# Start of the projection phase: identity matrix built inside the phase, position loads moved to the Activation queue, order of the sync engine's prologue, and a shorter computation of the rope angles

A Trainium2 kernel in raw Bass, reviewed for correctness before it was run.

## The reference

~~~python
import math
import jax, jax.numpy as jnp
from jax import lax
import numpy as np
D_MODEL = 1024
BATCH = 1
SEQ = 2048
DEPTH = 1
CHUNK = 64
ROPE_THETA = 10000.0
A_HEADS = 8
A_KV_HEADS = 2
A_HEAD_DIM = 64
A_WINDOW = 128
A_WINDOW_CHUNKS = A_WINDOW // CHUNK
B_HEADS = 4
B_HEAD_DIM = 64
B_V_DIM = 2 * B_HEAD_DIM
Q_BLOCK = 128
N_GROUPS = 4
EXPERTS_PER_GROUP = 8
N_EXPERTS = N_GROUPS * EXPERTS_PER_GROUP
TOP_K = 2
EXPERT_FF = 512
ALPHA = (2.0 * DEPTH) ** 0.25
BETA = (8.0 * DEPTH) ** -0.25
LN_EPS = 1e-5
RMS_EPS = 1e-5
NEG_INF = -1e30
A_Q_W = A_HEADS * A_HEAD_DIM
A_KV_W = A_KV_HEADS * A_HEAD_DIM
B_QK_W = B_HEADS * 2 * B_HEAD_DIM
B_V_W = B_HEADS * B_V_DIM
GATE_W = 2 * D_MODEL
IN_SIZES = [A_Q_W, A_KV_W, A_KV_W, B_QK_W, B_QK_W, B_V_W, GATE_W]
IN_W = sum(IN_SIZES)
IN_SPLITS = [int(v) for v in np.cumsum(IN_SIZES[:-1])]
kernel_name = 'hybrid_swa_sink_diffattn_hmoe_deepnorm'
def layer_norm(x, g, b):
    xf = x.astype(jnp.float32)
    mu = jnp.mean(xf, -1, keepdims=True)
    var = jnp.mean(jnp.square(xf - mu), -1, keepdims=True)
    y = (xf - mu) * lax.rsqrt(var + LN_EPS) * g.astype(jnp.float32) + b.astype(jnp.float32)
    return y.astype(x.dtype)
def rope_tables(positions, dim):
    inv = 1.0 / (ROPE_THETA ** (jnp.arange(0, dim, 2, dtype=jnp.float32) / dim))
    ang = positions.astype(jnp.float32)[..., None] * inv
    return jnp.cos(ang)[:, :, None, :], jnp.sin(ang)[:, :, None, :]
def apply_rope(x, cos, sin):
    xf = x.astype(jnp.float32)
    x1, x2 = jnp.split(xf, 2, axis=-1)
    return jnp.concatenate([x1 * cos - x2 * sin, x2 * cos + x1 * sin], -1).astype(x.dtype)
def window_chunks(t, n):
    nc = t.shape[1]
    pad = [(0, 0), (0, 0)] + [(0, 0)] * (t.ndim - 2)
    parts = []
    for s in range(n - 1, -1, -1):
        pad[1] = (s, 0)
        parts.append(jnp.pad(t[:, :nc - s], pad))
    return jnp.concatenate(parts, axis=2)
def swa_sink_attention(q, k, v, sinks):
    b, s, _, d = q.shape
    nc = s // CHUNK
    grp = A_HEADS // A_KV_HEADS
    qc = q.reshape(b, nc, CHUNK, A_KV_HEADS, grp, d)
    kb = window_chunks(k.reshape(b, nc, CHUNK, A_KV_HEADS, d), A_WINDOW_CHUNKS)
    vb = window_chunks(v.reshape(b, nc, CHUNK, A_KV_HEADS, d), A_WINDOW_CHUNKS)
    sc = jnp.einsum('bnqkgd,bnjkd->bnkgqj', qc, kb).astype(jnp.float32) * (d ** -0.5)
    shift = A_WINDOW_CHUNKS - 1 - jnp.arange(A_WINDOW_CHUNKS * CHUNK) // CHUNK
    valid = jnp.arange(nc)[:, None] >= shift[None, :]
    sc = jnp.where(valid[None, :, None, None, None, :], sc, NEG_INF)
    sink = sinks.astype(jnp.float32).reshape(1, 1, A_KV_HEADS, grp, 1, 1)
    m = jnp.maximum(jnp.max(sc, -1, keepdims=True), sink)
    e = jnp.exp(sc - m)
    p = e / (jnp.sum(e, -1, keepdims=True) + jnp.exp(sink - m))
    o = jnp.einsum('bnkgqj,bnjkd->bnqkgd', p.astype(v.dtype), vb)
    return o.reshape(b, s, A_HEADS * d)
def diff_attention(q, k, v, lam, subln_g, lambda_init):
    b, s, h, _, d = q.shape
    nb = s // Q_BLOCK
    q_blocks = jnp.moveaxis(q.reshape(b, nb, Q_BLOCK, h, 2, d), 1, 0)
    key_chunk = jnp.arange(s) // CHUNK
    scale = d ** -0.5
    def block(args):
        qb, i = args
        sc = jnp.einsum('bqhmd,bshmd->bhmqs', qb, k).astype(jnp.float32) * scale
        q_chunk = (i * Q_BLOCK + jnp.arange(Q_BLOCK)) // CHUNK
        mask = key_chunk[None, :] <= q_chunk[:, None]
        p = jax.nn.softmax(jnp.where(mask, sc, NEG_INF), axis=-1)
        a = p[:, :, 0] - lam * p[:, :, 1]
        return jnp.einsum('bhqs,bshe->bqhe', a.astype(v.dtype), v)
    o = lax.map(block, (q_blocks, jnp.arange(nb)))
    o = jnp.moveaxis(o, 0, 1).reshape(b, s, h, B_V_DIM)
    of = o.astype(jnp.float32)
    of = of * lax.rsqrt(jnp.mean(jnp.square(of), -1, keepdims=True) + RMS_EPS)
    of = of * subln_g.astype(jnp.float32) * (1.0 - lambda_init)
    return of.astype(v.dtype).reshape(b, s, h * B_V_DIM)
def hierarchical_moe(x, w_group, b_group, w_router, b_router, w_gate_up, w_down):
    b, s, dm = x.shape
    t = b * s
    xt = x.reshape(t, dm)
    glog = (xt @ w_group + b_group).astype(jnp.float32)
    pg = jax.nn.softmax(glog, -1)
    gsel = jnp.argmax(glog, -1)
    pg_sel = jnp.take_along_axis(pg, gsel[:, None], 1)[:, 0]
    elog = (xt @ w_router + b_router).astype(jnp.float32).reshape(t, N_GROUPS, EXPERTS_PER_GROUP)
    elog = jnp.take_along_axis(elog, gsel[:, None, None], 1)[:, 0]
    pe = jax.nn.softmax(elog, -1)
    topv, topi = lax.top_k(pe, TOP_K)
    wts = pg_sel[:, None] * topv / jnp.sum(topv, -1, keepdims=True)
    eid = (gsel[:, None] * EXPERTS_PER_GROUP + topi).reshape(-1)
    order = jnp.argsort(eid)
    tok = order // TOP_K
    sizes = jnp.bincount(eid, length=N_EXPERTS).astype(jnp.int32)
    xs = xt[tok]
    hgu = lax.ragged_dot(xs, w_gate_up, sizes)
    g, u = jnp.split(hgu, 2, axis=-1)
    ys = lax.ragged_dot(jax.nn.silu(g) * u, w_down, sizes)
    ys = ys * wts.reshape(-1)[order][:, None].astype(ys.dtype)
    out = jnp.zeros((t, dm), ys.dtype).at[tok].add(ys)
    return out.reshape(b, s, dm)
def setup_inputs(seed: int = 0) -> dict:
    key = jax.random.key(seed)
    ks = jax.random.split(key, 24)
    L, D = DEPTH, D_MODEL
    f32 = jnp.float32
    nrm = lambda k, shape, std: (jax.random.normal(k, shape, f32) * std)
    x = jax.random.normal(ks[0], (BATCH, SEQ, D), f32)
    offs = jax.random.randint(ks[1], (BATCH, 1), 0, 1024, dtype=jnp.int32)
    positions = (jnp.arange(SEQ, dtype=jnp.int32)[None, :] + offs).astype(jnp.int32)
    return {
        'x': x,
        'positions': positions,
        'w_in': nrm(ks[2], (L, D, IN_W), D ** -0.5),
        'b_gate': nrm(ks[3], (L, GATE_W), 0.02),
        'sinks': nrm(ks[4], (L, A_HEADS), 0.5),
        'lambda_q1': nrm(ks[5], (L, B_HEAD_DIM), 0.1),
        'lambda_k1': nrm(ks[6], (L, B_HEAD_DIM), 0.1),
        'lambda_q2': nrm(ks[7], (L, B_HEAD_DIM), 0.1),
        'lambda_k2': nrm(ks[8], (L, B_HEAD_DIM), 0.1),
        'subln_g': 1.0 + nrm(ks[9], (L, B_V_DIM), 0.02),
        'w_proj_a': nrm(ks[10], (L, A_Q_W, D), BETA * A_Q_W ** -0.5),
        'w_proj_b': nrm(ks[11], (L, B_V_W, D), BETA * B_V_W ** -0.5),
        'w_out': nrm(ks[12], (L, D, D), BETA * D ** -0.5),
        'ln1_g': 1.0 + nrm(ks[13], (L, D), 0.02),
        'ln1_b': nrm(ks[14], (L, D), 0.02),
        'w_group': nrm(ks[15], (L, D, N_GROUPS), D ** -0.5),
        'b_group': nrm(ks[16], (L, N_GROUPS), 0.01),
        'w_router': nrm(ks[17], (L, D, N_EXPERTS), D ** -0.5),
        'b_router': nrm(ks[18], (L, N_EXPERTS), 0.01),
        'w_gate_up': nrm(ks[19], (L, N_EXPERTS, D, 2 * EXPERT_FF), D ** -0.5),
        'w_down': nrm(ks[20], (L, N_EXPERTS, EXPERT_FF, D), BETA * EXPERT_FF ** -0.5),
        'ln2_g': 1.0 + nrm(ks[21], (L, D), 0.02),
        'ln2_b': nrm(ks[22], (L, D), 0.02),
    }
def reference(x, positions, w_in, b_gate, sinks, lambda_q1, lambda_k1, lambda_q2, lambda_k2,
              subln_g, w_proj_a, w_proj_b, w_out, ln1_g, ln1_b, w_group, b_group, w_router,
              b_router, w_gate_up, w_down, ln2_g, ln2_b):
    b, s, _ = x.shape
    cos, sin = rope_tables(positions, A_HEAD_DIM)
    for l in range(DEPTH):
        h = x
        proj = h @ w_in[l]
        aq, ak, av, bq, bk, bv, gpre = jnp.split(proj, IN_SPLITS, axis=-1)
        aq = apply_rope(aq.reshape(b, s, A_HEADS, A_HEAD_DIM), cos, sin)
        ak = apply_rope(ak.reshape(b, s, A_KV_HEADS, A_HEAD_DIM), cos, sin)
        av = av.reshape(b, s, A_KV_HEADS, A_HEAD_DIM)
        oa = swa_sink_attention(aq, ak, av, sinks[l])
        lambda_init = 0.8 - 0.6 * math.exp(-0.3 * l)
        lam = (jnp.exp(jnp.sum(lambda_q1[l].astype(jnp.float32) * lambda_k1[l].astype(jnp.float32)))
               - jnp.exp(jnp.sum(lambda_q2[l].astype(jnp.float32) * lambda_k2[l].astype(jnp.float32)))
               + lambda_init)
        bq = apply_rope(bq.reshape(b, s, 2 * B_HEADS, B_HEAD_DIM), cos, sin).reshape(b, s, B_HEADS, 2, B_HEAD_DIM)
        bk = apply_rope(bk.reshape(b, s, 2 * B_HEADS, B_HEAD_DIM), cos, sin).reshape(b, s, B_HEADS, 2, B_HEAD_DIM)
        bv = bv.reshape(b, s, B_HEADS, B_V_DIM)
        ob = diff_attention(bq, bk, bv, lam, subln_g[l], lambda_init)
        ga, gb = jnp.split(jax.nn.sigmoid(gpre + b_gate[l]), 2, axis=-1)
        mix = (ga * (oa @ w_proj_a[l]) + gb * (ob @ w_proj_b[l])) @ w_out[l]
        x = layer_norm(ALPHA * h + mix, ln1_g[l], ln1_b[l])
        ff = hierarchical_moe(x, w_group[l], b_group[l], w_router[l], b_router[l], w_gate_up[l], w_down[l])
        x = layer_norm(ALPHA * x + ff, ln2_g[l], ln2_b[l])
    return x
_drawn_inputs = setup_inputs
def setup_inputs(seed=0):
    import zlib
    import numpy as np
    out = dict(_drawn_inputs(seed))
    spreads = {}
    factors = {'b_gate': 8.0,
     'sinks': 200.0,
     'lambda_q1': 176.275,
     'lambda_k1': 3.495,
     'lambda_q2': 4.37,
     'lambda_k2': 5.533,
     'subln_g': 20.618,
     'b_group': 22.554,
     'b_router': 15.597,
     'ln2_g': 20.683,
     'ln2_b': 21.381,
     'w_proj_a': 4.61}
    for name, (base, spread) in spreads.items():
        noise = np.random.default_rng([zlib.crc32(name.encode()), seed]).standard_normal(out[name].shape)
        drawn = base * np.exp(spread * noise) if base else spread * noise
        out[name] = __import__('jax').numpy.asarray(drawn.astype(out[name].dtype))
    for name, factor in factors.items():
        out[name] = (out[name] * factor).astype(out[name].dtype)
    return out
~~~

## The kernel before

This version passed the check below.

Parts that the change does not touch are left out, as marked.

~~~python
import math
from contextlib import ExitStack
import numpy as np
import concourse.bass as bass
from concourse import mybir
from concourse.alu_op_type import AluOpType as ALU
F32 = mybir.dt.float32
F32R = mybir.dt.float32r
I32 = mybir.dt.int32
ACT = mybir.ActivationFunctionType
AX = mybir.AxisListType
P = 128
SEQ = 2048
D = 1024
KD = D // P
NT = SEQ // P
CHUNK = 64
HD = 64
HALF = HD // 2
A_HEADS = 8
A_KV = 2
B_HEADS = 4
BV = 128
NG = 4
EPG = 8
NE = NG * EPG
FF = 512
ALPHA = 2.0 ** 0.25
EPS = 1e-5
NEG = -1e30
SCALE = HD ** -0.5
LAM_INIT = 0.8 - 0.6 * math.exp(0.0)
A_Q = A_HEADS * HD
A_K = A_KV * HD
B_QK = B_HEADS * 2 * HD
B_V = B_HEADS * BV
QKV = A_Q + 2 * A_K + 2 * B_QK + B_V
GATE = 2 * D
BANK = 512
GROUPS = [(0, 512, 0), (512, 128, 128), (768, 512, 0), (1280, 512, 0), (1792, 0, 512)]
PIECE0 = [0, 4, 5, 9]
NPIECE = 13
VW = A_K + B_V
MAXT = (2 * SEQ) // P + NE - 1
class Phase:
# ... lines 46 to 53 left out
            self.nc.clear_and_free_semaphores(self.used)
            self.nc.all_engine_barrier()
        return done
    def sb(self, name, shape, dt=F32):
        return self.ctx.enter_context(self.nc.sbuf_tensor(f"{self.name}_{name}", shape, dt))
    def ps(self, name, shape, dt=F32):
        return self.ctx.enter_context(self.nc.psum_tensor(f"{self.name}_{name}", shape, dt))
    def sem(self, name):
        self.used.append(self.nc.alloc_semaphore(f"{self.name}_{name}"))
        return self.used[-1]
    def sems(self, name, n):
        return [self.sem(f"{name}{i}") for i in range(n)]
    def block(self):
        return self.ctx.enter_context(self.nc.Block())
def settled(eng, passed):
    eng.sem_inc(passed, 1)
def f(ap):
    return ap.bitcast(F32)
def constants_phase(nc, ident, identr):
    with Phase(nc, "c") as ph:
        zeroed, made = ph.sem("zeroed"), ph.sem("made")
        block = ph.block()
        @block.gpsimd
        def _(pool):
            nc.gpsimd.memset(ident[:], 0.0).then_inc(zeroed, 1)
            pool.wait_ge(zeroed, 1)
            nc.gpsimd.affine_select(out=ident[:], in_=ident[:], compare_op=ALU.not_equal, fill=1.0, base=0,
                                    pattern=[[-1, P]], channel_multiplier=1).then_inc(made, 1)
            pool.wait_ge(made, 1)
def project_phase(nc, x, w_in, positions, inv_freq, w_hi, w_lo, cos_t, sin_t, nsin_t, ident, xt_hi, xt_lo, qk_hi, qk_lo, v_hi, v_lo):
    HX = D // 2
    QK = 2
    SLOTS = KD // QK
    two_pi = 2.0 * math.pi
    PI_IN = 3.1415925
    c1 = 6.28125
    c2 = float(np.float32(1.934051513671875e-3))
    c3 = float(two_pi - c1 - c2)
    with Phase(nc, "j") as ph:
        x_in = ph.sb("x_in", [P, 2, D])
        xh = ph.sb("xh", [P, 2, D], F32R)
        xl = ph.sb("xl", [P, 2, D], F32R)
        by_cos = ph.sb("by_cos", [P, 2, BANK])
        by_sin = ph.sb("by_sin", [P, 2, BANK])
        turned = ph.sb("turned", [P, 2, BANK])
        staged = ph.sb("staged", [P, 2 * (NPIECE * P + VW)], F32R)
        qkh = staged[:, 0:NPIECE * P].rearrange("p (c n) -> p c n", n=P)
# ... lines 101 to 103 left out
        pos_i = ph.sb("pos_i", [P, NT], I32)
        pos_f = ph.sb("pos_f", [P, NT])
        inv = ph.sb("inv", [P, HALF])
        ang, tmp, red, turns, counted = (buf.rearrange("p (t d) -> p t d", d=HALF) for buf in
                                         (by_cos[:, 0, :], by_cos[:, 1, :], by_sin[:, 0, :], by_sin[:, 1, :], turned[:, 0, :]))
        turns_i = counted.bitcast(I32)
        w_loaded, w_his, w_los = ph.sems("w_loaded", SLOTS), ph.sem("w_his"), ph.sems("w_los", SLOTS)
        tables_in, table_step, angles, tables = ph.sem("tables_in"), ph.sem("table_step"), ph.sems("angles", 2), ph.sem("tables")
        pg = [ph.ps(f"pg{j}", [P, BANK]) for j in range(5)]
        pt = [ph.ps(f"pt{j}", [P, BANK]) for j in range(2)]
        px = ph.ps("px", [P, HX])
        x_loaded = ph.sems("x_loaded", 2)
        x_turned, x_hi, x_lo, x_stored = ph.sem("x_turned"), ph.sem("x_hi"), ph.sem("x_lo"), ph.sems("x_stored", 2)
        product = ph.sems("product", 5)
        v_hi_done, v_lo_done = ph.sem("v_hi_done"), ph.sem("v_lo_done")
        scaled, rotated = ph.sem("scaled"), ph.sem("rotated")
        transposed, qk_hi_done, qk_lo_done = ph.sem("transposed"), ph.sem("qk_hi_done"), ph.sem("qk_lo_done")
        stored = ph.sem("stored")
        block = ph.block()
        ROT = [j for j, g in enumerate(GROUPS) if g[1]]
        VOFF = {1: 0, 4: A_K}
        def part_of(j, q):
            c0, rot, v = GROUPS[j]
            w = rot + v
            raw = f(staged[:, q * QK * BANK:q * QK * BANK + QK * w]).rearrange("p (k n) -> p k n", n=w)
            return slice(q * QK, (q + 1) * QK), slice(c0, c0 + w), raw
        @block.sync
        def _(sp):
            def load(t, u):
                sp.dma_start(x_in[:, u, :], x[0, bass.ts(t, P), :]).then_inc(x_loaded[u], 16)
            def store(t, u):
                sp.wait_ge(x_lo, 2 * t + 3)
                sp.dma_start(xt_hi[bass.ds(t, 1)], f(xh[:, u, :])).then_inc(x_stored[u], 16)
                sp.dma_start(xt_lo[bass.ds(t, 1)], f(xl[:, u, :])).then_inc(x_stored[u], 16)
            def load_w(j, q):
                ks, cs, raw = part_of(j, q)
                if j:
                    sp.wait_ge(w_los[q], j)
                rows = slice(q * QK * P, (q + 1) * QK * P)
                sp.dma_start(raw, w_in[0, rows, cs].rearrange("(k p) n -> p k n", p=P)).then_inc(w_loaded[q], 16)
            for u in range(2):
                sp.sem_inc(x_stored[u], 32)
            with nc.allow_non_contiguous_dma("one position a partition"):
                sp.dma_start(pos_i[:], positions.rearrange("b (t p) -> p (b t)", p=P)).then_inc(tables_in, 16)
            sp.dma_start(inv[:], inv_freq.to_broadcast([P, HALF])).then_inc(tables_in, 16)
            load(0, 0)
            for q in range(SLOTS):
                load_w(0, q)
            load(1, 1)
            for j in range(1, len(GROUPS)):
                for q in range(SLOTS):
                    load_w(j, q)
            with sp.Fori(0, NT // 2 - 1) as i:
                for u in range(2):
                    t = 2 * i + u
                    sp.wait_ge(x_turned, 2 * t + 2)
                    load(t + 2, u)
                    store(t, u)
            store(NT - 2, 0)
            store(NT - 1, 1)
            for u in range(2):
                sp.wait_ge(x_stored[u], 32 * (NT // 2 + 1))
        def over_tiles(eng, tile):
            tile(0, 0, 0, False)
            tile(1, 0, 1, False)
            with eng.Fori(1, NT // 2 - 1) as i:
                for u in range(2):
                    tile(2 * i + u, i, u, False)
            tile(NT - 2, NT // 2 - 1, 0, False)
            tile(NT - 1, NT // 2 - 1, 1, True)
        @block.tensor
        def _(pe):
# ... lines 176 to 218 left out
                    group(t, u, 3)
                    turn(i, u, 0)
                    turn(i, u, 1)
                    group(t, u, 4)
                    turn(i, u, 2)
                    turn(i, u, 3)
                else:
                    group(t, u, 0)
                    group(t, u, 1)
                    next_x(0)
                    group(t, u, 2)
                    turn(i, u, 0)
                    group(t, u, 3)
                    next_x(1)
                    turn(i, u, 1)
                    turn(i, u, 2)
                    group(t, u, 4)
                    turn(i, u, 3)
            turn_x(0, 0, 0, 0)
            turn_x(0, 0, 0, 1)
            over_tiles(pe, tile)
        @block.gpsimd
        def _(pool):
            pool.sem_inc(rotated, 2)
            def add(t, r):
                n, w = 4 * t + r, GROUPS[ROT[r]][1]
                pool.wait_ge(scaled, n + 5)
                pool.wait_ge(transposed, n + 1)
                nc.gpsimd.tensor_tensor(turned[:, r % 2, 0:w], by_cos[:, r % 2, 0:w], by_sin[:, r % 2, 0:w],
                                        ALU.add).then_inc(rotated, 1)
            for r in range(4):
                add(0, r)
            with pool.Fori(1, NT) as t:
                for r in range(4):
                    add(t, r)
        @block.scalar
        def _(act):
            act.sem_inc(stored, 64)
            def high_w(j):
                for q in range(SLOTS):
                    ks, cs, raw = part_of(j, q)
                    act.wait_ge(w_loaded[q], 16 * (j + 1))
                    nc.scalar.activation(w_hi[:, ks, cs], raw, ACT.Copy).then_inc(w_his, 1)
            def high_x(t, k, u, half):
                act.wait_ge(x_turned, 2 * t + half + 1)
                if half == 0:
                    act.wait_ge(x_stored[u], 32 * (k + 1))
                nc.scalar.activation(xh[:, u, half * HX:(half + 1) * HX], px[:], ACT.Copy).then_inc(x_hi, 1)
            def tile(t, i, u, last):
# ... lines 268 to 288 left out
                    act.wait_ge(scaled, ROT.index(1) + 5)
                v_part(1)
                if not first:
                    next_x(0)
                pieces(0)
                if not first:
                    next_x(1)
                pieces(1)
                pieces(2)
                v_part(4)
                pieces(3)
                act.wait_ge(v_lo_done, 2 * t + 4)
                act.wait_ge(qk_lo_done, 4 * t + 6)
                cols = bass.ts(t, P)
                act.dma_start(qk_hi[:, :, cols].rearrange("c p n -> p c n"), f(qkh[:])).then_inc(stored, 16)
                act.dma_start(qk_lo[:, :, cols].rearrange("c p n -> p c n"), f(qkl[:])).then_inc(stored, 16)
                act.dma_start(v_hi[bass.ds(t, 1)].rearrange("a p n -> p (a n)"), f(vh[:])).then_inc(stored, 16)
                act.dma_start(v_lo[bass.ds(t, 1)].rearrange("a p n -> p (a n)"), f(vl[:])).then_inc(stored, 16)
            high_x(0, 0, 0, 0)
            high_x(0, 0, 0, 1)
            high_w(0)
            high_w(1)
            high_w(2)
            for n, (table, reduced) in enumerate(((sin_t, red), (cos_t, turns))):
                act.wait_ge(angles[n], 1)
                nc.scalar.activation(table[:], reduced, ACT.Sin).then_inc(tables, 1)
            act.wait_ge(tables, 2)
            nc.scalar.activation(nsin_t[:], sin_t[:], ACT.Copy, scale=-1.0).then_inc(tables, 1)
            over_tiles(act, tile)
            act.wait_ge(stored, 64 * (NT + 1))
        @block.vector
        def _(dve):
            dve.sem_inc(scaled, 4)
            dve.sem_inc(v_lo_done, 2)
            dve.sem_inc(qk_lo_done, 2)
            dve.sem_inc(x_lo, 1)
            def low_x(t, u, half):
                dve.wait_ge(x_hi, 2 * t + half + 1)
                at = slice(half * HX, (half + 1) * HX)
                nc.vector.tensor_tensor(xl[:, u, at], px[:], f(xh[:, u, at]), ALU.subtract).then_inc(x_lo, 1)
            def low_w(j):
                for q in range(SLOTS):
                    ks, cs, raw = part_of(j, q)
# ... lines 332 to 338 left out
            def tile(t, i, u, last):
                first = isinstance(t, int) and t == 0
                def next_x(half):
                    if not last:
                        low_x(t + 1, 1 - u, half)
                def rotate(r):
                    j = ROT[r]
                    w, b = GROUPS[j][1], r % 2
# ... lines 347 to 360 left out
                    last.then_inc(scaled, 1)
                def low_v(j):
                    _, rot, v = GROUPS[j]
                    dve.wait_ge(v_hi_done, 2 * t + (1 if j == 1 else 2))
                    at = slice(VOFF[j], VOFF[j] + v)
                    nc.vector.tensor_tensor(vl[:, at], pg[j][:, rot:rot + v], f(vh[:, at]), ALU.subtract).then_inc(v_lo_done, 1)
                def low(r):
                    w = GROUPS[ROT[r]][1]
                    dve.wait_ge(qk_hi_done, 4 * t + r + 1)
                    at = slice(PIECE0[r], PIECE0[r] + w // P)
                    nc.vector.tensor_tensor(qkl[:, at, :].rearrange("p c n -> p (c n)"), pt[r % 2][:, 0:w],
                                            f(qkh[:, at, :]).rearrange("p c n -> p (c n)"), ALU.subtract).then_inc(qk_lo_done, 1)
                dve.wait_ge(stored, 64 * (t + 1))
                if first:
                    low_w(2)
                if first:
                    dve.wait_ge(tables, 3)
                rotate(0)
                rotate(1)
                if first:
                    next_x(0)
                    low_w(3)
                    rotate(2)
                    next_x(1)
                    low_w(4)
                    rotate(3)
                    low_v(1)
                    low(0)
                else:
                    low_v(1)
                    next_x(0)
                    rotate(2)
                    low(0)
                    rotate(3)
                    next_x(1)
                low(1)
                low(2)
                low_v(4)
                low(3)
            dve.wait_ge(tables_in, 32)
            link(nc.vector.tensor_copy(pos_f[:], pos_i[:]))
            link(nc.vector.tensor_tensor(ang, pos_f[:].unsqueeze(2).to_broadcast([P, NT, HALF]),
                                         inv[:].unsqueeze(1).to_broadcast([P, NT, HALF]), ALU.mult))
            for n, out in enumerate((red, turns)):
                link(nc.vector.tensor_scalar(out, ang, 1.0 / two_pi, 0.25 * n, ALU.mult, ALU.add))
                link(nc.vector.tensor_copy(turns_i, out))
                link(nc.vector.tensor_copy(out, turns_i))
                link(nc.vector.scalar_tensor_tensor(tmp, out, -c1, ang, ALU.mult, ALU.add))
                link(nc.vector.scalar_tensor_tensor(tmp, out, -c2, tmp, ALU.mult, ALU.add))
                link(nc.vector.scalar_tensor_tensor(tmp, out, -c3, tmp, ALU.mult, ALU.add))
                link(nc.vector.tensor_scalar(tmp, tmp, 0.5 * math.pi * n, None, ALU.add))
                link(nc.vector.tensor_scalar(out, tmp, math.pi, -two_pi, ALU.is_gt, ALU.mult))
                link(nc.vector.tensor_tensor(tmp, tmp, out, ALU.add))
                link(nc.vector.tensor_scalar(out, tmp, -math.pi, two_pi, ALU.is_lt, ALU.mult))
                link(nc.vector.tensor_tensor(tmp, tmp, out, ALU.add))
                link(nc.vector.tensor_scalar(tmp, tmp, PI_IN, None, ALU.min))
                nc.vector.tensor_scalar(out, tmp, -PI_IN, None, ALU.max).then_inc(angles[n], 1)
                if n == 0:
                    low_x(0, 0, 0)
                    low_x(0, 0, 1)
                    low_w(0)
                    low_w(1)
            over_tiles(dve, tile)
def window_attention_phase(nc, sinks, ident, qk_hi, qk_lo, v_hi, v_lo, oa, w_slices, w_hi, w_lo):
    assert len(w_slices) == NT
    W = CHUNK + P
    GH = A_HEADS // A_KV
    assert A_KV == 2
    UNITS = A_KV * NT
    PAIRS = GH // 2
    M = W + P
    with Phase(nc, "a") as ph:
        qs = ph.sb("qs", [P, 2, A_HEADS, 2 * P], F32R)
        kh = ph.sb("kh", [P, 2, A_KV, CHUNK + 2 * P], F32R)
        kl = ph.sb("kl", [P, 2, A_KV, CHUNK + 2 * P], F32R)
        vz = ph.sb("vz", [P, 2, 2, 2, 2, A_KV, HD], F32R)
        vc = ph.sb("vc", [P, 2, 2, 2, A_KV, HD], F32R)
        pr = ph.sb("pr", [P, A_KV, PAIRS, 2 * W])
        tph = ph.sb("tph", [P, A_KV, PAIRS, P], F32R)
        tpl = ph.sb("tpl", [P, A_KV, PAIRS, P], F32R)
# ... lines 441 to 477 left out
        def _(sp):
# ... lines 479 to 510 left out
            first_qk(sp, 0, qk_hi)
            sp.dma_start(sink[:], sinks.rearrange("a (g h) -> a g h", g=A_KV).to_broadcast([P, A_KV, GH])).then_inc(sink_in, 16)
            load_qk(0, 1, 1, qk_second)
            sp.wait_ge(v_zeroed, 1)
# ... lines 515 to 529 left out
        def _(pool):
# ... lines 531 to 540 left out
            nc.gpsimd.memset(mask_f[0:1, P + M + P:P + M + W], NEG).then_inc(mask_step, 1)
            def low_w(n):
                pool.wait_ge(w_his, n + 1)
                nc.gpsimd.tensor_tensor(w_lo[:, n, :], raw[:, n % 2, :], f(w_hi[:, n, :]), ALU.subtract).then_inc(w_los, 1)
# ... lines 545 to 649 left out
        def _(dve):
# ... lines 651 to 653 left out
            def maxima(n):
                g = n % 2
                dve.wait_ge(scores, n + 1)
                nc.vector.tensor_reduce(mx[:, g, :].rearrange("p (a b) -> p a b", b=2),
                                        bank[g][:, :, 0:2 * W].rearrange("p a (b w) -> p a b w", b=2),
                                        axis=AX.X, op=ALU.max).then_inc(maxed, 1)
                dve.wait_ge(maxed, 3 * n + 1)
                nc.vector.scalar_tensor_tensor(m[:, g, :], mx[:, g, :], SCALE, sink[:, g, :], ALU.mult, ALU.max).then_inc(maxed, 1)
                dve.wait_ge(maxed, 3 * n + 2)
                nc.vector.tensor_tensor(diff[:, g, :], sink[:, g, :], m[:, g, :], ALU.subtract)
                nc.vector.tensor_scalar(nb[:, g, :], m[:, g, :], -1.0, None, ALU.mult).then_inc(maxed, 1)
            def scale(n):
                g = n % 2
# ... lines 667 to 669 left out
                nc.vector.tensor_tensor(parts[:, g].rearrange("p h s d -> p h (s d)"), po[g][:].rearrange("p h s d -> p h (s d)"),
                                        inv[:, g, :].unsqueeze(2).to_broadcast([P, GH, 2 * HD]), ALU.mult).then_inc(scaled, 1)
            def invert(n):
                g = n % 2
                dve.wait_ge(exped, n + 1)
                nc.vector.tensor_tensor(den[:, g, :], sums[:, g, :], se[:, g, :], ALU.add).then_inc(summed, 1)
                dve.wait_ge(summed, 2 * n + 1)
                nc.vector.reciprocal(inv[:, g, :], den[:, g, :]).then_inc(summed, 1)
            def lows(n):
                g = n % 2
# ... lines 680 to 698 left out
def diff_attention_phase(nc, w_in, b_gate, xt_hi, xt_lo, gates, lambdas, ident, qk_hi, qk_lo, v_hi, v_lo, ob):
    MAPS = 2
    NQ = SEQ // P
    NCH = SEQ // BANK
    AHEAD = 3
    groups = [(i * P + P + BANK - 1) // BANK for i in range(NQ)]
    before = [sum(groups[:i]) for i in range(NQ + 1)]
    GB = before[NQ]
    SB = MAPS * GB
# ... lines 708 to 723 left out
    PASSES = 3 * KD
    cols = [keys(*step).stop - keys(*step).start for step in steps]
    def width(made):
        return sum(keys(i, g).stop - keys(i, g).start for _, i, g in made)
    FIRST = 1
# ... lines 729 to 744 left out
    RAW = 4
# ... lines 746 to 750 left out
    with Phase(nc, "b") as ph:
# ... lines 752 to 795 left out
        def _(sp):
# ... lines 797 to 826 left out
            def load_bias(h):
                if h >= 2:
                    sp.wait_ge(g_biased, NT * (h - 1))
                sp.dma_start(g_bias[:, h % 2, :], b_gate[:, h * BANK:(h + 1) * BANK].to_broadcast([P, BANK])).then_inc(g_bias_in[h % 2], 16)
            load_q(0, 0)
            load_k(0, 0)
            for n, lam in enumerate(lambdas):
                sp.dma_start(lam_in[:, n, :], lam.to_broadcast([P, HD])).then_inc(lam_loaded, 16)
            load_v(0, 0)
            for k in range(RAW):
# ... lines 837 to 981 left out
        def _(act):
# ... lines 983 to 993 left out
            def finish(h, i):
# ... lines 995 to 997 left out
                if k >= 2:
                    act.wait_ge(added, k - 1)
                nc.scalar.activation(parts[:, i % 2].rearrange("p s d -> p (s d)"), po[:], ACT.Copy, scale=inv[:, i % (AHEAD + 1), 0:1]).then_inc(scaled, 1)
            def high_w(h, k):
                if h and k < KD - 1:
# ... lines 1003 to 1041 left out
        def _(dve):
# ... lines 1043 to 1050 left out
            dve.wait_ge(lam_step, 3)
            nc.vector.tensor_scalar(neg_lam[:], neg_lam[:], -LAM_INIT, None, ALU.add).then_inc(lam_step, 1)
            dve.wait_ge(lam_step, 4)
            def copies(h, i, g):
# ... lines 1055 to 1064 left out
            def bias(h, i):
                u = i % (AHEAD + 1)
                dve.wait_ge(maxed, NQ * h + i + 1)
                nc.vector.tensor_scalar(nb[:, u, :], mall[:, u, :], -SCALE, None, ALU.mult).then_inc(biased, 1)
            def invert(h, i):
                u, k = i % (AHEAD + 1), NQ * h + i
                dve.wait_ge(exped, MAPS * (k + 1))
                if k > AHEAD:
                    dve.wait_ge(scaled, k - AHEAD)
                nc.vector.reciprocal(inv[:, u, :], sums[:, u, :]).then_inc(inverted, 1)
            def weigh(h, i):
                u, k = i % (AHEAD + 1), NQ * h + i
# ... lines 1077 to 1086 left out
            def low(h, i, g):
# ... lines 1088 to 1091 left out
                nc.vector.tensor_tensor(tl[:, n % 2, 0:ks.stop - ks.start], pt[n % 2][:, 0:ks.stop - ks.start],
                                        f(th[:, n % 2, 0:ks.stop - ks.start]), ALU.subtract).then_inc(t_lo, 1)
            def low_w(h, k):
                dve.wait_ge(g_w_hi, KD * h + k + 1)
                nc.vector.tensor_tensor(g_wl[:, k, :], g_raw[:, k % RAW, :], f(g_wh[:, k, :]), ALU.subtract).then_inc(g_w_lo, 1)
# ... lines 1097 to 1145 left out
def merge_phase(nc, ident, w_hi, w_lo, oa, ob, gates, x, subln_g, ln_g, ln_b, x1, acc, w_group, b_group, w_router, b_router, lg):
    KA, KB = A_Q // P, B_V // P
    NL = NG + NE
    B = BANK // P
    NBATCH = NT // B
    FROM_DRAM = NT - 2
    with Phase(nc, "m") as ph:
# ... lines 1153 to 1205 left out
        def _(sp):
# ... lines 1207 to 1223 left out
            load_o(0, 0)
            sp.dma_start(sg[:], subln_g.to_broadcast([P, BV])).then_inc(sg_in, 16)
            load_g(0, 0)
            load_o(1, 1)
# ... lines 1228 to 1230 left out
            for src, dst in ((ln_g, gam), (ln_b, bet)):
                sp.dma_start(dst[:], src.to_broadcast([P, D])).then_inc(vec_in, 16)
            with nc.allow_non_contiguous_dma("short rows of the router's weights"):
                sp.dma_start(wr[:, :, 0:NG], w_group[0].rearrange("(k p) n -> p k n", p=P)).then_inc(wr_in, 16)
                sp.dma_start(wr[:, :, NG:], w_router[0].rearrange("(k p) n -> p k n", p=P)).then_inc(wr_in, 16)
            sp.dma_start(br[:, 0:NG], b_group.to_broadcast([P, NG])).then_inc(wr_in, 16)
            sp.dma_start(br[:, NG:], b_router.to_broadcast([P, NE])).then_inc(wr_in, 16)
            over_steps(sp, step)
# ... lines 1239 to 1263 left out
        def _(pe):
            def turn(src, done, ks=range(KD)):
                for k in ks:
                    last = nc.tensor.transpose(pt[:, k * P:(k + 1) * P], src[:, k * P:(k + 1) * P], ident[:])
                last.then_inc(done, 1)
            def part(out, hi, lo, ks, w0, first, end):
                for k in ks:
                    for j in range(D // BANK):
# ... lines 1272 to 1430 left out
        def _(pool):
# ... lines 1432 to 1434 left out
            for half in range(2):
                pool.wait_ge(fold_step, half + 1)
                nc.gpsimd.affine_select(out=fold[:], in_=fold[:], compare_op=ALU.not_equal, fill=1.0, base=-half * NL,
                                        pattern=[[-1, NL]], channel_multiplier=1).then_inc(fold_step, 1)
            pool.wait_ge(vec_in, 32)
            def step(t, k, u):
# ... lines 1441 to 1450 left out
        def _(dve):
            dve.wait_ge(sg_in, 16)
            nc.vector.tensor_scalar(sg[:], sg[:], 1.0 - LAM_INIT, None, ALU.mult).then_inc(vec_step, 1)
            dve.wait_ge(vec_step, 3)
            def heads(ap):
                return ap.rearrange("p (h d) -> p h d", h=B_HEADS)
            def rms(t, k, u):
# ... lines 1458 to 1467 left out
                dve.wait_ge(rms_step, 3 * t + 2)
                nc.vector.tensor_tensor(heads(b), heads(b), ri[:].unsqueeze(2).to_broadcast([P, B_HEADS, BV]), ALU.mult).then_inc(rms_step, 1)
                dve.wait_ge(rms_step, 3 * t + 3)
                nc.vector.tensor_tensor(heads(b), heads(b), sg[:].unsqueeze(1).to_broadcast([P, B_HEADS, BV]), ALU.mult).then_inc(normed, 1)
            def low_ab(t):
                dve.wait_ge(ab_hi, t + 1)
# ... lines 1474 to 1502 left out
            def read_logits(i):
                dve.wait_ge(folded, i + 1)
                nc.vector.tensor_tensor(lg[:, B * i:B * (i + 1), :], pl, br[:].unsqueeze(1).to_broadcast([P, B, NL]), ALU.add).then_inc(logits, 1)
            def step(t, k, u):
                if is_tile(t - 1):
# ... lines 1508 to 1536 left out
def route_phase(nc, lg, bounds, idx, weight, x1_pad, raw, load_raw):
    SLOTS = MAXT + 1
    with Phase(nc, "r") as ph:
# ... lines 1540 to 1574 left out
        QUARTERS = [(c, slice(n * NT // 2, (n + 1) * NT // 2)) for c in range(2) for n in range(2)]
        @block.sync
        def _(sp):
            for n in range(raw.shape[1]):
                load_raw(sp, raw, 0, n).then_inc(raw_in, 16)
            sp.wait_ge(consts, 10)
            sp.dma_start(x1_pad, zero[:]).then_inc(zeroed, 16)
            sp.wait_ge(raw_in, 16 * raw.shape[1])
            sp.wait_ge(zeroed, 16)
        @block.gpsimd
        def _(pool):
            nc.gpsimd.iota(desc_i[:], [[-1, EPG]], base=EPG, channel_multiplier=0).then_inc(desc_made, 1)
            nc.gpsimd.memset(ones[:], 1.0).then_inc(consts, 1)
            nc.gpsimd.memset(tri[:], 0.0).then_inc(consts, 1)
            pool.wait_ge(consts, 2)
            nc.gpsimd.affine_select(out=tri[:], in_=tri[:], compare_op=ALU.is_ge, fill=-1.0, base=-1,
                                    pattern=[[1, P]], channel_multiplier=-1).then_inc(consts, 1)
            nc.gpsimd.memset(same[:], 1.0).then_inc(consts, 1)
            pool.wait_ge(consts, 4)
            nc.gpsimd.memset(same[:, :, 0], 0.0).then_inc(consts, 1)
            nc.gpsimd.iota(count_i[:], [[1, P]], base=0, channel_multiplier=0).then_inc(consts, 1)
            nc.gpsimd.iota(token_i[:], [[P, NT]], base=1, channel_multiplier=1).then_inc(consts, 1)
            nc.gpsimd.iota(lane_i[:], [[0, 1]], base=0, channel_multiplier=1).then_inc(consts, 1)
            nc.gpsimd.memset(ones32[:], 1.0).then_inc(consts, 1)
            nc.gpsimd.memset(zero[:], 0.0).then_inc(consts, 1)
# ... lines 1600 to 1629 left out
        def _(dve):
# ... lines 1631 to 1696 left out
            for c in range(2):
                tt(here[:, c], count_f[:, 0:SLOTS].unsqueeze(1).to_broadcast([P, NT, SLOTS]),
                   slot_tile[:, c, :].unsqueeze(2).to_broadcast([P, NT, SLOTS]), ALU.is_equal).then_inc(in_tile, 1)
            dve.wait_ge(placed, 1)
            for c, ts_of in QUARTERS:
# ... lines 1702 to 1709 left out
            nc.vector.tensor_copy(weight[:], table[:, SLOTS:2 * SLOTS]).then_inc(found, 1)
            ts(token[:], table[:, 0:SLOTS], -1.0, None, ALU.add).then_inc(found, 1)
            ts(empty[:], table[:, 0:SLOTS], 0.0, None, ALU.is_equal).then_inc(found, 1)
            dve.wait_ge(found, 1)
            tt(weight[:], weight[:], table[:, 2 * SLOTS:], ALU.add)
            dve.wait_ge(found, 3)
            nc.vector.scalar_tensor_tensor(idx[:], empty[:], spare_lane[:], token[:], ALU.mult, ALU.add)
def expert_phase(nc, ident, x1, idx, weight, bounds, raw, load_raw, acc):
    EARLY = 4
    LATE_X = 6
    TURN_AT = 3 * KD // 4
    KF = FF // P
    NS = KD + KF
    PIECES = 2
    HP = FF // PIECES
    HX = D // 2
    with Phase(nc, "e") as ph:
# ... lines 1727 to 1767 left out
        def _(pool):
# ... lines 1769 to 1775 left out
            def add_rows(g):
# ... lines 1777 to 1781 left out
                pool.indirect_dma_start(out=acc, out_offset=bass.IndirectOffsetOnAxis(ap=idx_out[:, 0:1], axis=0),
                                        in_=yo[:], in_offset=None, compute_op=ALU.add).then_inc(added, 16)
            def expert(e, first):
                b0, b1 = (0, tiles(pool, e)[1]) if first else tiles(pool, e, least=1)
                pool.wait_ge(x_turned, 2 * b0 + 2)
# ... lines 1787 to 1795 left out
            gather(0)
            nc.gpsimd.memset(yo[:], 0.0).then_inc(zeroed, 1)
            pool.wait_ge(zeroed, 1)
            settled(pool, passed)
            pool.dma_start(acc[SEQ:, :], yo[:]).then_inc(added, 16)
# ... lines 1801 to 1866 left out
        def _(act):
# ... lines 1868 to 1877 left out
            def high_x(g, half):
                act.wait_ge(x_turned, 2 * g + half + 1)
                nc.scalar.activation(xh[:, half * HX:(half + 1) * HX], px[:, half * HX:(half + 1) * HX], ACT.Copy).then_inc(x_hi, 1)
            def tile(g, early_of=None):
                def silu(p):
                    act.wait_ge(gu_done, PIECES * g + p + 2)
# ... lines 1884 to 1923 left out
        def _(dve):
            dve.sem_inc(x_lo, 2)
            def low(e, s):
                dve.wait_ge(w_hi, NS * e + s + 1)
                nc.vector.tensor_tensor(wl[:, slot(e, s), :], raw[:, s:s + 1, :], f(wh[:, slot(e, s), :]), ALU.subtract).then_inc(w_lo, 1)
            def low_x(g, half):
                dve.wait_ge(x_hi, 2 * g + half + 1)
                at = slice(half * HX, (half + 1) * HX)
                nc.vector.tensor_tensor(xl[:, at], px[:, at], f(xh[:, at]), ALU.subtract).then_inc(x_lo, 1)
            def tile(g, early_of=None):
                def multiply(p):
                    dve.wait_ge(silu_done, PIECES * g + p + 1)
# ... lines 1936 to 1969 left out
def final_phase(nc, acc, ln_g, ln_b, out):
    NB = NT
    with Phase(nc, "o") as ph:
# ... lines 1973 to 1983 left out
        def _(sp):
# ... lines 1985 to 1991 left out
            for src, dst in ((ln_g, gam), (ln_b, bet)):
                sp.dma_start(dst[:], src.to_broadcast([P, D])).then_inc(vec_in, 16)
            for t in range(2, NT):
                load(t)
# ... lines 1996 to 2020 left out
        def _(dve):
            nc.vector.memset(eps[:], EPS / (ALPHA * ALPHA)).then_inc(eps_set, 1)
            def average(t):
                dve.wait_ge(summed, t + 1)
                nc.vector.tensor_scalar(off[:, t:t + 1], total[:, t:t + 1], -1.0 / D, None, ALU.mult).then_inc(averaged, 1)
            def scale(t):
                zb = z[:, t, :]
# ... lines 2028 to 2034 left out
                dve.wait_ge(inverted, t + 1)
                dve.wait_ge(times, t + 1)
                nc.vector.scalar_tensor_tensor(zb, zb, rs[:, t:t + 1], bet[:], ALU.mult, ALU.add).then_inc(finished, 1)
            average(0)
            for t in range(NT):
                if t + 1 < NT:
                    average(t + 1)
                scale(t)
                shift(t)
def program(nc, a, out, phases=99):
    def dram(name, shape):
        return nc.dram_tensor(name, shape, F32, kind="Internal").ap()
    xt_hi, xt_lo = dram("xt_hi", (NT, P, D)), dram("xt_lo", (NT, P, D))
    qk_hi, qk_lo = dram("qk_hi", (NPIECE, P, SEQ)), dram("qk_lo", (NPIECE, P, SEQ))
    v_hi, v_lo = dram("v_hi", (NT, P, VW)), dram("v_lo", (NT, P, VW))
    gates = dram("gates", (SEQ, GATE))
    with ExitStack() as ctx:
        ident = ctx.enter_context(nc.sbuf_tensor("ident", [P, P], F32))
        constants_phase(nc, ident, None)
        with Phase(nc, "qkv") as ph:
            w_hi = ph.sb("w_hi", [P, KD, QKV], F32R)
            w_lo = ph.sb("w_lo", [P, KD, QKV], F32R)
            cos_t, sin_t, nsin_t = (ph.sb(n, [P, NT, HALF]) for n in ("cos", "sin", "nsin"))
            project_phase(nc, a["x"], a["w_in"], a["positions"], a["inv_freq"], w_hi, w_lo, cos_t, sin_t, nsin_t, ident, xt_hi, xt_lo, qk_hi, qk_lo, v_hi, v_lo)
        ob = dram("ob", (SEQ, B_V))
        diff_attention_phase(nc, a["w_in"], a["b_gate"], xt_hi, xt_lo, gates, [a["lambda_q1"], a["lambda_k1"], a["lambda_q2"], a["lambda_k2"]], ident, qk_hi, qk_lo, v_hi, v_lo, ob)
        oa = dram("oa", (SEQ, A_Q))
        x1, acc = dram("x1", (SEQ + P, D)), dram("acc", (SEQ + P, D))
        lg = ctx.enter_context(nc.sbuf_tensor("lg", [P, NT, NG + NE], F32))
        w_slices = [(a[w], k) for w in ("w_proj_a", "w_proj_b", "w_out") for k in range(a[w].shape[1] // P)]
        with Phase(nc, "mw") as ph:
            w_hi = ph.sb("w_hi", [P, len(w_slices), D], F32R)
            w_lo = ph.sb("w_lo", [P, len(w_slices), D], F32R)
            window_attention_phase(nc, a["sinks"], ident, qk_hi, qk_lo, v_hi, v_lo, oa, w_slices, w_hi, w_lo)
            merge_phase(nc, ident, w_hi, w_lo, oa, ob, gates, a["x"], a["subln_g"], a["ln1_g"], a["ln1_b"], x1, acc,
                        a["w_group"], a["b_group"], a["w_router"], a["b_router"], lg)
        bounds = ctx.enter_context(nc.sbuf_tensor("bounds", [P, NE + 1], I32))
        idx = ctx.enter_context(nc.sbuf_tensor("idx", [P, MAXT + 1], I32))
        weight = ctx.enter_context(nc.sbuf_tensor("weight", [P, MAXT + 1], F32))
# ... lines 2074 to 2084 left out
_INS = ["x", "positions", "w_in", "b_gate", "sinks", "lambda_q1", "lambda_k1", "lambda_q2", "lambda_k2", "subln_g",
        "w_proj_a", "w_proj_b", "w_out", "ln1_g", "ln1_b", "w_group", "b_group", "w_router", "b_router", "w_gate_up",
        "w_down", "ln2_g", "ln2_b"]
def kernel(**inputs):
# ... lines 2089 to 2093 left out
    aps = {name: nc.dram_tensor(name, v.shape, mybir.dt.from_np(v.dtype), kind="ExternalInput").ap()
           for name, v in arrays.items()}
    out = nc.dram_tensor("out", (1, SEQ, D), F32, kind="ExternalOutput").ap()
# ... lines 2097 to 2100 left out
~~~

## The change

The change shortens the start of the projection phase. The identity matrix is built by GpSimd inside this phase rather than in a phase of its own, so that phase's barriers go away. The sync engine begins at once with the first x tile and the weights, while the Activation queue loads positions and inverse frequencies. The cosine argument is derived from the reduced sine angle as pi/2 - |angle|, replacing a second range reduction, and the Vector engine's splits of x and w are interleaved with the remaining angle steps.

~~~diff
--- before.py
+++ after.py
@@ -68,19 +68,8 @@
 def settled(eng, passed):
     eng.sem_inc(passed, 1)
 def f(ap):
     return ap.bitcast(F32)
-def constants_phase(nc, ident, identr):
-    with Phase(nc, "c") as ph:
-        zeroed, made = ph.sem("zeroed"), ph.sem("made")
-        block = ph.block()
-        @block.gpsimd
-        def _(pool):
-            nc.gpsimd.memset(ident[:], 0.0).then_inc(zeroed, 1)
-            pool.wait_ge(zeroed, 1)
-            nc.gpsimd.affine_select(out=ident[:], in_=ident[:], compare_op=ALU.not_equal, fill=1.0, base=0,
-                                    pattern=[[-1, P]], channel_multiplier=1).then_inc(made, 1)
-            pool.wait_ge(made, 1)
 def project_phase(nc, x, w_in, positions, inv_freq, w_hi, w_lo, cos_t, sin_t, nsin_t, ident, xt_hi, xt_lo, qk_hi, qk_lo, v_hi, v_lo):
     HX = D // 2
     QK = 2
     SLOTS = KD // QK
@@ -118,8 +107,9 @@
         v_hi_done, v_lo_done = ph.sem("v_hi_done"), ph.sem("v_lo_done")
         scaled, rotated = ph.sem("scaled"), ph.sem("rotated")
         transposed, qk_hi_done, qk_lo_done = ph.sem("transposed"), ph.sem("qk_hi_done"), ph.sem("qk_lo_done")
         stored = ph.sem("stored")
+        ident_zeroed, ident_made = ph.sem("ident_zeroed"), ph.sem("ident_made")
         block = ph.block()
         ROT = [j for j, g in enumerate(GROUPS) if g[1]]
         VOFF = {1: 0, 4: A_K}
         def part_of(j, q):
@@ -140,20 +130,17 @@
                 if j:
                     sp.wait_ge(w_los[q], j)
                 rows = slice(q * QK * P, (q + 1) * QK * P)
                 sp.dma_start(raw, w_in[0, rows, cs].rearrange("(k p) n -> p k n", p=P)).then_inc(w_loaded[q], 16)
-            for u in range(2):
-                sp.sem_inc(x_stored[u], 32)
-            with nc.allow_non_contiguous_dma("one position a partition"):
-                sp.dma_start(pos_i[:], positions.rearrange("b (t p) -> p (b t)", p=P)).then_inc(tables_in, 16)
-            sp.dma_start(inv[:], inv_freq.to_broadcast([P, HALF])).then_inc(tables_in, 16)
             load(0, 0)
             for q in range(SLOTS):
                 load_w(0, q)
             load(1, 1)
             for j in range(1, len(GROUPS)):
                 for q in range(SLOTS):
                     load_w(j, q)
+            for u in range(2):
+                sp.sem_inc(x_stored[u], 32)
             with sp.Fori(0, NT // 2 - 1) as i:
                 for u in range(2):
                     t = 2 * i + u
                     sp.wait_ge(x_turned, 2 * t + 2)
@@ -233,13 +220,18 @@
                     turn(i, u, 1)
                     turn(i, u, 2)
                     group(t, u, 4)
                     turn(i, u, 3)
+            pe.wait_ge(ident_made, 1)
             turn_x(0, 0, 0, 0)
             turn_x(0, 0, 0, 1)
             over_tiles(pe, tile)
         @block.gpsimd
         def _(pool):
+            nc.gpsimd.memset(ident[:], 0.0).then_inc(ident_zeroed, 1)
+            pool.wait_ge(ident_zeroed, 1)
+            nc.gpsimd.affine_select(out=ident[:], in_=ident[:], compare_op=ALU.not_equal, fill=1.0, base=0,
+                                    pattern=[[-1, P]], channel_multiplier=1).then_inc(ident_made, 1)
             pool.sem_inc(rotated, 2)
             def add(t, r):
                 n, w = 4 * t + r, GROUPS[ROT[r]][1]
                 pool.wait_ge(scaled, n + 5)
@@ -303,8 +295,11 @@
                 act.dma_start(qk_hi[:, :, cols].rearrange("c p n -> p c n"), f(qkh[:])).then_inc(stored, 16)
                 act.dma_start(qk_lo[:, :, cols].rearrange("c p n -> p c n"), f(qkl[:])).then_inc(stored, 16)
                 act.dma_start(v_hi[bass.ds(t, 1)].rearrange("a p n -> p (a n)"), f(vh[:])).then_inc(stored, 16)
                 act.dma_start(v_lo[bass.ds(t, 1)].rearrange("a p n -> p (a n)"), f(vl[:])).then_inc(stored, 16)
+            with nc.allow_non_contiguous_dma("one position a partition"):
+                act.dma_start(pos_i[:], positions.rearrange("b (t p) -> p (b t)", p=P)).then_inc(tables_in, 16)
+            act.dma_start(inv[:], inv_freq.to_broadcast([P, HALF])).then_inc(tables_in, 16)
             high_x(0, 0, 0, 0)
             high_x(0, 0, 0, 1)
             high_w(0)
             high_w(1)
@@ -375,12 +370,13 @@
                     low_w(2)
                 if first:
                     dve.wait_ge(tables, 3)
                 rotate(0)
-                rotate(1)
                 if first:
                     next_x(0)
                     low_w(3)
+                rotate(1)
+                if first:
                     rotate(2)
                     next_x(1)
                     low_w(4)
                     rotate(3)
@@ -400,27 +396,26 @@
             dve.wait_ge(tables_in, 32)
             link(nc.vector.tensor_copy(pos_f[:], pos_i[:]))
             link(nc.vector.tensor_tensor(ang, pos_f[:].unsqueeze(2).to_broadcast([P, NT, HALF]),
                                          inv[:].unsqueeze(1).to_broadcast([P, NT, HALF]), ALU.mult))
-            for n, out in enumerate((red, turns)):
-                link(nc.vector.tensor_scalar(out, ang, 1.0 / two_pi, 0.25 * n, ALU.mult, ALU.add))
-                link(nc.vector.tensor_copy(turns_i, out))
-                link(nc.vector.tensor_copy(out, turns_i))
-                link(nc.vector.scalar_tensor_tensor(tmp, out, -c1, ang, ALU.mult, ALU.add))
-                link(nc.vector.scalar_tensor_tensor(tmp, out, -c2, tmp, ALU.mult, ALU.add))
-                link(nc.vector.scalar_tensor_tensor(tmp, out, -c3, tmp, ALU.mult, ALU.add))
-                link(nc.vector.tensor_scalar(tmp, tmp, 0.5 * math.pi * n, None, ALU.add))
-                link(nc.vector.tensor_scalar(out, tmp, math.pi, -two_pi, ALU.is_gt, ALU.mult))
-                link(nc.vector.tensor_tensor(tmp, tmp, out, ALU.add))
-                link(nc.vector.tensor_scalar(out, tmp, -math.pi, two_pi, ALU.is_lt, ALU.mult))
-                link(nc.vector.tensor_tensor(tmp, tmp, out, ALU.add))
-                link(nc.vector.tensor_scalar(tmp, tmp, PI_IN, None, ALU.min))
-                nc.vector.tensor_scalar(out, tmp, -PI_IN, None, ALU.max).then_inc(angles[n], 1)
-                if n == 0:
-                    low_x(0, 0, 0)
-                    low_x(0, 0, 1)
-                    low_w(0)
-                    low_w(1)
+            link(nc.vector.tensor_scalar(red, ang, 1.0 / two_pi, 0.0, ALU.mult, ALU.add))
+            link(nc.vector.tensor_copy(turns_i, red))
+            link(nc.vector.tensor_copy(red, turns_i))
+            low_x(0, 0, 0)
+            link(nc.vector.scalar_tensor_tensor(tmp, red, -c1, ang, ALU.mult, ALU.add))
+            link(nc.vector.scalar_tensor_tensor(tmp, red, -c2, tmp, ALU.mult, ALU.add))
+            link(nc.vector.scalar_tensor_tensor(tmp, red, -c3, tmp, ALU.mult, ALU.add))
+            low_x(0, 0, 1)
+            low_w(0)
+            link(nc.vector.tensor_scalar(red, tmp, math.pi, -two_pi, ALU.is_gt, ALU.mult))
+            link(nc.vector.tensor_tensor(tmp, tmp, red, ALU.add))
+            link(nc.vector.tensor_scalar(red, tmp, -math.pi, two_pi, ALU.is_lt, ALU.mult))
+            link(nc.vector.tensor_tensor(tmp, tmp, red, ALU.add))
+            nc.vector.tensor_scalar(red, tmp, PI_IN, -PI_IN, ALU.min, ALU.max).then_inc(angles[0], 1)
+            dve.wait_ge(angles[0], 1)
+            link(nc.vector.scalar_tensor_tensor(turns, red, -1.0, red, ALU.mult, ALU.min))
+            nc.vector.tensor_scalar(turns, turns, 0.5 * math.pi, None, ALU.add).then_inc(angles[1], 1)
+            low_w(1)
             over_tiles(dve, tile)
 def window_attention_phase(nc, sinks, ident, qk_hi, qk_lo, v_hi, v_lo, oa, w_slices, w_hi, w_lo):
     assert len(w_slices) == NT
     W = CHUNK + P
@@ -2049,9 +2044,8 @@
     v_hi, v_lo = dram("v_hi", (NT, P, VW)), dram("v_lo", (NT, P, VW))
     gates = dram("gates", (SEQ, GATE))
     with ExitStack() as ctx:
         ident = ctx.enter_context(nc.sbuf_tensor("ident", [P, P], F32))
-        constants_phase(nc, ident, None)
         with Phase(nc, "qkv") as ph:
             w_hi = ph.sb("w_hi", [P, KD, QKV], F32R)
             w_lo = ph.sb("w_lo", [P, KD, QKV], F32R)
             cos_t, sin_t, nsin_t = (ph.sb(n, [P, NT, HALF]) for n in ("cos", "sin", "nsin"))
~~~

## The check

The check is the build for the chip, then a run in the instruction-level simulator with its race detector on. The run must end, and the outputs must be finite and agree with the reference within bounds. The ways it can end:

A. it passes
B. a data race: two accesses to the same memory (SBUF, PSUM or DRAM) that nothing orders, a PSUM bank conflict among them
C. a semaphore race: a wait that different increments can meet, or an increment or clear that is not ordered with a wait and can change what the wait sees
D. deadlock or hang: instructions wait on each other for ever, whether the build finds the cycle, the simulator stops, or the run times out
E. NaN or inf turns up in an output or on the way
F. wrong values: finite, but they differ from the reference by more than the check allows
G. a read of memory that was never written or still holds another tile's data, or an access out of bounds
H. the build refuses the kernel: no space, an operand or instruction that the hardware rules do not allow, or a check of the builder such as low-precision accumulation
I. the chip stops the program with an error

## The review, before the run

**Least trusted place: the sync prologue and `x_stored`.** The pair `sp.sem_inc(x_stored[u], 32)` was the first thing SP did. It now stands after the whole loop `for j in range(1, len(GROUPS))` of `load_w(j, q)`.

- Who waits on it: `high_x(t, k, u, half)` on ScalarE has, for `half == 0`, `act.wait_ge(x_stored[u], 32 * (k + 1))`. The first call is `high_x(0, 0, 0, 0)`, so it needs `x_stored[0] >= 32`.
- Who else can raise it: only the two DMAs of `store`, which SP issues inside and after its `Fori`. Those come later still, so only the `sem_inc` can supply the first 32.
- What SP must pass first: `load_w(1, 0)` runs `sp.wait_ge(w_los[0], 1)`. That guards the reuse of the raw region in `staged` and is met by the Vector engine's `low_w(0)`.
- What `low_w(0)` needs: it follows `low_x(0, 0, 0)` in the Vector stream, which does `dve.wait_ge(x_hi, 1)`. `x_hi` is incremented only by ScalarE's `high_x`, whose first call is the one that waits. `low_w(0)` also subtracts `w_hi`, which `high_w(0)` writes after both `high_x` calls in the ScalarE stream.

With numbers: SP issues `load(0, 0)`, four `load_w(0, q)` and `load(1, 1)`, then stops at `w_los[0] >= 1` with the value 0. PE transposes x and raises `x_turned` to 1; the second half can go no further than `px` allows. ScalarE passes `x_turned >= 1` and stops at `x_stored[0] >= 32` with the value 0. The Vector engine does five angle steps and stops at `x_hi >= 1` with the value 0.

The cycle is SP → Vector → ScalarE → SP. Each engine's stream is in order, so the later `sem_inc` cannot overtake the wait. The bodies of `low_w` and `link` are partly elided. However, the visible pre-increments on the Vector engine are only `scaled`, `v_lo_done`, `qk_lo_done` and `x_lo`, and the `if j:` guard shows that `w_los` starts at zero.

Moving only the `x_stored[0]` credit would not suffice. `load_w(4, q)` needs `low_w(3)`, which follows `next_x(0)` in tile 0, and that needs `high_x(1, 0, 1, 0)` and `x_stored[1] >= 32`.

**Identity matrix.** The memset is ordered before the select by `ident_zeroed`. PE does `pe.wait_ge(ident_made, 1)` before its first `turn_x`. Later phases come after the phase-end barrier. Safe.

**Position loads.** The two DMAs on the Activation queue add 16 each to `tables_in`. The reader waits for 32, which is the full sum, so sharing one semaphore is sound. Neither needs `x_stored`. Safe.

**Angle numerics.** `red` is clamped to ±3.1415925. `turns = min(-red, red) + pi/2` lies in about [-pi/2, pi/2], and sin of it is cos(red). Both `angles[0]` and `angles[1]` reach 1, matching the two ScalarE waits. The added `dve.wait_ge(angles[0], 1)` orders `red` before its reuse. Safe.

**Buffers.** `turns_i` aliases `turned[:, 0, :]`. GpSimd writes that only after `scaled >= 5`, which follows the tables in the Vector stream. `tmp` and `turns` alias `by_cos` and `by_sin`, which are next written by `rotate` after `tables >= 3`. Safe.

**Moved `rotate(1)`.** The order of increments on `scaled` is unchanged. ScalarE's `scaled >= 6` in the first tile now depends on `next_x(0)` and `low_w(3)` coming first. The elided ScalarE lines must place their counterparts ahead of that wait. This is a second doubt of the same kind, but it is reached only after the cycle above.

**Build.** Operand shapes and operators are ordinary, the non-contiguous load keeps its permission, and two semaphores replace two. No refusal is expected, and no race occurs in the few instructions that run before the stall.

Chances: A 2%, B 1%, C 1%, D 93%, E 0.5%, F 1%, G 0.5%, H 1%, I 0%.

Forecast: D

## The result

The version deadlocked.

~~~text
DeadlockException: Deadlock detected!
simulate(): machine quiescent with 29 timeline(s) still parked — deadlock:
  core 0 I-1215: parked on SemWait { wait: SyncWait { sync_type: semaphore, id: 128, ant_name: Some("j_scaled"), wait_mode: sem_ge_imm, wait_value: Some(5), wait_reg: None }, receive_overhead_ns: 8 }
  core 0 I-1270: parked on SemWait { wait: SyncWait { sync_type: semaphore, id: 119, ant_name: Some("j_x_stored0"), wait_mode: sem_ge_imm, wait_value: Some(32), wait_reg: None }, receive_overhead_ns: 8 }
  core 0 I-1272: parked on DeviceAcquire { device: Engine { engine: Activation, component: WAIT_STAGE }, role: OTHER, parts: DeviceParts { mask: 65535, mode: 0 } }
  core 0 I-1274: parked on DeviceAcquire { device: Engine { engine: Activation, component: WAIT_STAGE }, role: OTHER, parts: DeviceParts { mask: 65535, mode: 0 } }
  core 0 I-1276: parked on DeviceAcquire { device: Engine { engine: Activation, component: WAIT_STAGE }, role: OTHER, parts: DeviceParts { mask: 65535, mode: 0 } }
  core 0 I-1278: parked on DeviceAcquire { device: Engine { engine: Activation, component: WAIT_STAGE }, role: OTHER, parts: DeviceParts { mask: 65535, mode: 0 } }
  core 0 I-1280: parked on DeviceAcquire { device: Engine { engine: Activation, component: WAIT_STAGE }, role: OTHER, parts: DeviceParts { mask: 65535, mode: 0 } }
  core 0 I-1282: parked on DeviceAcquire { device: Engine { engine: Activation, component: WAIT_STAGE }, role: OTHER, parts: DeviceParts { mask: 65535, mode: 0 } }
  core 0 I-1284: parked on DeviceAcquire { device: Engine { engine: Activation, component: WAIT_STAGE }, role: OTHER, parts: DeviceParts { mask: 65535, mode: 0 } }
  core 0 I-1286: parked on DeviceAcquire { device: Engine { engine: Activation, component: WAIT_STAGE }, role: OTHER, parts: DeviceParts { mask: 65535, mode: 0 } }
  core 0 I-1294: parked on DeviceAcquire { device: Engine { engine: Activation, component: ISSUE_QUEUE }, role: OTHER, parts: DeviceParts { mask: 65535, mode: 0 } }
  core 0 I-1561: parked on SemWait { wait: SyncWait { sync_type: semaphore, id: 117, ant_name: Some("j_x_hi"), wait_mode: sem_ge_imm, wait_value: Some(1), wait_reg: None }, receive_overhead_ns: 7 }
  core 0 I-1562: parked on DeviceAcquire { device: Engine { engine: DVE, component: WAIT_STAGE }, role: OTHER, parts: DeviceParts { mask: 65535, mode: 0 } }
  core 0 I-1564: parked on DeviceAcquire { device: Engine { engine: DVE, component: WAIT_STAGE }, role: OTHER, parts: DeviceParts { mask: 65535, mode: 0 } }
~~~

## The repair

A later version passed the same check. Against the failing version:

~~~diff
--- before.py
+++ after.py
@@ -126,26 +126,27 @@
                 sp.dma_start(xt_hi[bass.ds(t, 1)], f(xh[:, u, :])).then_inc(x_stored[u], 16)
                 sp.dma_start(xt_lo[bass.ds(t, 1)], f(xl[:, u, :])).then_inc(x_stored[u], 16)
             def load_w(j, q):
                 ks, cs, raw = part_of(j, q)
                 if j:
                     sp.wait_ge(w_los[q], j)
                 rows = slice(q * QK * P, (q + 1) * QK * P)
                 sp.dma_start(raw, w_in[0, rows, cs].rearrange("(k p) n -> p k n", p=P)).then_inc(w_loaded[q], 16)
             load(0, 0)
-            for q in range(SLOTS):
+            load_w(0, 0)
+            for u in range(2):
+                sp.sem_inc(x_stored[u], 32)
+            for q in range(1, SLOTS):
                 load_w(0, q)
             load(1, 1)
             for j in range(1, len(GROUPS)):
                 for q in range(SLOTS):
                     load_w(j, q)
-            for u in range(2):
-                sp.sem_inc(x_stored[u], 32)
             with sp.Fori(0, NT // 2 - 1) as i:
                 for u in range(2):
                     t = 2 * i + u
                     sp.wait_ge(x_turned, 2 * t + 2)
                     load(t + 2, u)
                     store(t, u)
             store(NT - 2, 0)
             store(NT - 1, 1)
             for u in range(2):
~~~

## Which parts matter

Each of these was run through the same check:

- only the part of the repair at lines 135 to 135 (from `for q in range(SLOTS):`) of the failing version: failed with a data race ("RaceCondition: Single-core race (core 0) / WRITE(j_xh) without proper synchronization with prior op READ(j_xh) that updates j_x_stored0 to 80, but this WRITE only waited on j_x_stored0 >= 64. The prior op is SDMA packets on HWDGE queue of SP (qSPDynamicHW) engines 0,1,2,3,4,5,6,7,8,9,10,11,12,13,14,15 (#23 on engine 0). / Prior Instruction I-122 :  SP DMACopy out=[dt.float32@xt_hi_set:R[SP_tmp_120][[1024, 128], [1, 1024]], R64[SP_bcreg1_lo:SP_bcreg1_hi]] in=[dt.float32@j_xh_set:[[2048, 128], [1, 1024]], R64[SP_bcreg1_lo:SP_bcreg1_hi]] queue=qSPDynamicHW ")
- only the part of the repair at lines 141 to 142 (from `for u in range(2):`) of the failing version: deadlocked, as before

## Why

**The fault.** The change moved the two starting credits of `x_stored`,

`for u in range(2): sp.sem_inc(x_stored[u], 32)`,

from the head of SP's stream to a place behind all the weight loads. That made three in-order streams wait on each other.

- **ScalarE.** After its two position loads come `high_x(0, 0, 0, 0)`, `high_x(0, 0, 0, 1)` and then `high_w(0)`. The first call has `half == 0` and `k = 0`, so it waits for `x_stored[0] >= 32`. It increments `x_hi` only after that wait.
- **Vector.** After five angle steps comes `low_x(0, 0, 0)`, which waits for `x_hi >= 2 * 0 + 0 + 1 = 1`. `low_w(0)` stands later in the same stream.
- **SP.** `load(0, 0)`, four `load_w(0, q)` and `load(1, 1)` pass without a wait, because `if j:` skips it for `j = 0`. Next is `load_w(1, 0)` with `sp.wait_ge(w_los[0], 1)`. The credit stands after this loop, and the stores, the only other increments of `x_stored`, come later still.

SP therefore waits for `low_w(0)`, which is behind Vector's wait on `x_hi`. That increment is behind ScalarE's wait on `x_stored[0]`, and its increment is behind SP's wait.

The message shows two of these edges directly: `j_x_stored0` with wait value 32 and `j_x_hi` with wait value 1. `j_scaled` at 5 matches GpSimd's `add(0, 0)`, `n + 5` with `n = 0`. It is a victim, because `rotate(0)` lies further down the stalled Vector stream. The ScalarE and DVE lines parked on `DeviceAcquire` are instructions queued behind the two stalled ones. SP's own wait is not among the printed lines and is read from the code.

**The repair.** It has two halves, and the partial runs show that both are needed.

- Inserting the credits after `load_w(0, 0)` puts them behind two DMA issues that wait for nothing, and ahead of every `w_los` wait. This breaks the cycle.
- Deleting the old pair keeps the credit single. With the insertion alone, `x_stored[u]` received 32 twice. ScalarE's wait for `k = 1`, `32 * (1 + 1) = 64`, was then met by credits alone. The first store of slot 0 adds 16 to 64 and gives 80, the value in the race message. So `high_x` could overwrite `xh` while that store was still reading it.
- Deletion alone leaves no credit at all, and that run deadlocked as before.

Together they cure the fault. The count is again 32 plus 32 per completed pair of stores, so the wait for `k` means that `k` pairs have landed. SP's final wait for `32 * (NT // 2 + 1) = 288` equals 32 plus eight pairs.

**Not involved.** The identity matrix inside the phase, the position loads on the Activation queue, the shorter angle computation and the later `rotate(1)` all stay in the version that passed.

**Not settled.** Moving only the `x_stored[0]` credit was not run. By the code it would stall later at `load_w(4, 0)`, which needs `low_w(3)`. That follows `next_x(0)` in tile 0, which needs `x_stored[1]`. The ScalarE side of that path is partly left out. The body of `low_w` is left out in part and that of `turn_x` wholly, so that `low_w(j)` raises `w_los[q]` is inferred from the code around it.

## On a chip

It would hang on a chip too: each engine executes its own stream, and no instruction ahead of the three waits can raise the missing semaphores, so the run would end in a timeout. This rests on the order of the code and on the Trainium skill's "Debugging Trainium Hangs", which lists an unsatisfiable set of semaphore waits as a usual cause of a hang; no chip run is shown.

## The review in hindsight

The review was right in both cause and letter. The deciding step was to ask who else could supply the first 32: "Those come later still, so only the `sem_inc` can supply the first 32." It then listed what SP must pass before reaching that line, and found `sp.wait_ge(w_los[0], 1)`, `low_w(0)`, `low_x(0, 0, 0)` and `high_x` in a closed ring.

Its predicted stopping values, `x_stored[0] >= 32` on ScalarE and `x_hi >= 1` on Vector, are the ones in the message. It also marked `low_w` and `link` as partly left out; that `low_w(0)` reads `w_hi` and raises `w_los[0]` was inferred there, since the printed lines do not show it.

Its second doubt, the later `rotate(1)` against ScalarE's `scaled >= 6`, was stated as reachable only after the cycle. The passing version keeps that order, so the doubt is closed.

It found the remaining changes safe, and the passing version keeps them all.

## What to carry to other kernels

A starting credit on a semaphore is part of the dependency graph. When it moves down a stream, list every wait it now stands behind and check that none of them depends on work that stands behind the wait for the credit in the engine that needs it. Give the credit exactly once: here, with none the kernel deadlocked, and with two the reuse wait could pass before the store had finished reading, which the race detector reported. After moving such a line, recount the semaphore from its start to its final wait.
